# A change to a kernel

A Trainium2 kernel in raw Bass. Each change is traced through the code before it is run; then its result is given, and at the end why.

## The inputs

From the reference program:

~~~python
D_MODEL = 1024
BATCH = 1
SEQ = 256
DEPTH = 1
RNN_WIDTH = 512
RNN_BLOCKS = 8
RNN_BLOCK = RNN_WIDTH // RNN_BLOCKS
RNN_CONV = 4
RG_C = 8.0
NSA_HEADS = 8
NSA_KV_HEADS = 2
HEAD_DIM = 64
NSA_GROUP = NSA_HEADS // NSA_KV_HEADS
NSA_WIDTH = NSA_HEADS * HEAD_DIM
KV_WIDTH = NSA_KV_HEADS * HEAD_DIM
N_NSA_BRANCHES = 3
CMP_LEN = 32
CMP_STRIDE = 16
CMP_HIDDEN = 128
SEL_LEN = 64
SEL_TOPK = 16
WINDOW = 512
Q_BLOCK = 128
SC_WIDTH = 512
SC_CONV = 3
N_MIXERS = 3
N_GROUPS = 4
EXPERTS_PER_GROUP = 8
N_EXPERTS = N_GROUPS * EXPERTS_PER_GROUP
EXPERT_HIDDEN = 256
TOPK_IN_GROUP = 2
IN_SPLITS = (RNN_WIDTH, RNN_WIDTH, NSA_WIDTH) + (KV_WIDTH,) * 6 + (NSA_HEADS * N_NSA_BRANCHES,) + (SC_WIDTH,) * 3 + (N_MIXERS * D_MODEL,)
IN_WIDTH = sum(IN_SPLITS)
RMS_EPS = 1e-6
NEG_INF = -1e30
FORCE_SCORE = 1e6
kernel_name = 'hybrid_rglru_nsa_shortconv_hmoe'
~~~

The reference program's inputs, by name, type and shape:

~~~text
x: float32 [1, 256, 1024]
mix_norm: float32 [1, 1024]
w_in: float32 [1, 1024, 6936]
rnn_conv_w: float32 [1, 4, 512]
rnn_conv_b: float32 [1, 512]
rg_wa: float32 [1, 8, 64, 64]
rg_ba: float32 [1, 8, 64]
rg_wx: float32 [1, 8, 64, 64]
rg_bx: float32 [1, 8, 64]
rg_lambda: float32 [1, 512]
cmp_pe: float32 [1, 2, 32, 64]
cmp_w1: float32 [1, 2, 2048, 128]
cmp_b1: float32 [1, 2, 128]
cmp_w2: float32 [1, 2, 128, 64]
cmp_b2: float32 [1, 2, 64]
q_norm: float32 [1, 64]
k_norm: float32 [1, 3, 64]
sc_conv_w: float32 [1, 3, 512]
w_rnn_out: float32 [1, 512, 1024]
w_nsa_out: float32 [1, 512, 1024]
w_sc_out: float32 [1, 512, 1024]
w_out: float32 [1, 1024, 1024]
ffn_norm: float32 [1, 1024]
router_group_w: float32 [1, 1024, 4]
router_group_b: float32 [1, 4]
router_expert_w: float32 [1, 1024, 32]
router_expert_b: float32 [1, 32]
exp_w_gate: float32 [1, 32, 1024, 256]
exp_w_up: float32 [1, 32, 1024, 256]
exp_w_down: float32 [1, 32, 256, 1024]
~~~

## The kernel

This version passes the check below. Parts that the changes do not touch are left out, as marked.

~~~python
from contextlib import ExitStack
import numpy as np
import concourse.bass as bass
from concourse import mybir
fp32 = mybir.dt.float32
i32 = mybir.dt.int32
ALU = mybir.AluOpType
ACT = mybir.ActivationFunctionType
AX = mybir.AxisListType
P = 128
S, D = 256, 1024
TT = S // P
KD = D // P
W4 = 512
CT = W4 // P
HD = 64
HEADS, GROUPS = 8, 2
HG = HEADS // GROUPS
NCMP, CL, CS = 15, 32, 16
LP = CL // 2
RNN_TAPS, SC_TAPS = 4, 3
NEG = -1e30
EPS = 1e-6
E, EG = 32, 4
NG = E // EG
F = 256
SLOTS = 32
MAXR = S // SLOTS
RING = 6
SLOT = 4096
CB = 512
C_RX, C_RY, C_Q, C_KC, C_KSL, C_KWN, C_SB, C_SC, C_SH, C_MG = (
    0, 512, 1024, 1536, 1792, 2048, 2328, 2840, 3352, 3864)
KVA = C_KWN - C_KC
KVB = C_SB - C_KWN
BR = (0, 2, 1)
LOADS = (["q", "kva", "kvb", "rx", "cmp", "ry", "sb", "sc", "sh"]
         + [f"{x}{b}" for b in BR for x in ("ga", "gb", "w")] + ["wo0", "wo1"])
LI = {n: i for i, n in enumerate(LOADS)}
UNITS = [(0, 0), (1, 0), (0, 1), (1, 1)]
def fills_of_unit(u):
    tt = UNITS[u][1]
    return [f"pt{u}_{br}{sb}" for br in range(2) for sb in range(tt + 1)] + [f"ptc{u}", f"o{u}"]
FILLS = (["par"] + [f"xT{i}" for i in range(4)] + ["q0", "q1", "kvs", "kc", "vc", "kvw0", "kvw1", "rx0", "rx1",
         "qT0", "qT1", "kTs", "kTw", "hid", "ry0", "ry1", "cmp2", "r0", "r1", "i0", "i1", "kcT",
         "sb0", "sb1", "Sc0", "Sc1", "sc0", "sc1"] + fills_of_unit(0) + ["sh0", "sh1"] + fills_of_unit(1)
         + ["ga0_0", "ga0_1"] + fills_of_unit(2) + ["gb0_0", "gb0_1"] + fills_of_unit(3)
         + [f"p0_{i}" for i in range(4)]
         + [f"{x}{b}_{i}" for b in BR[1:] for x, m in (("ga", 2), ("gb", 2), ("p", 4)) for i in range(m)]
         + [f"mT{i}" for i in range(4)] + [f"wo{i}" for i in range(4)]
         + ["x2T0", "x2T1", "rl0", "x2T2", "x2T3", "rl1", "pos"])
FI = {n: i for i, n in enumerate(FILLS)}
LAST_USE = {"q": "q1", "kva": "vc", "kvb": "kvw1", "rx": "rx1", "cmp": "hid", "ry": "ry1", "sb": "sb1", "sc": "sc1",
            "sh": "sh1", "wo0": "wo3", "wo1": "wo3"}
for _b in BR:
    LAST_USE.update({f"ga{_b}": f"ga{_b}_1", f"gb{_b}": f"gb{_b}_1", f"w{_b}": f"p{_b}_3"})
ROWS, _at = {}, 0
for _n, _k in (("cw", 16), ("cb", 4), ("sw", 12), ("ba", 4), ("bx", 4), ("lam", 4), ("b1", 2), ("qn", 1),
               ("kn", 3), ("pe", 32)):
    ROWS[_n] = _at
    _at += _k
NROWS = _at
KR = 36
def trunk(nc, x, mix_norm, w_in, rnn_conv_w, rnn_conv_b, rg_wa, rg_ba, rg_wx, rg_bx, rg_lambda,
# ... lines 65 to 69 left out
    with ctx:
        def sb(name, shape, dt=fp32):
            return ctx.enter_context(nc.sbuf_tensor(name, shape, dt))
        def sem(name):
            return ctx.enter_context(nc.semaphore(name))
        ring = sb("ring", [P, RING, SLOT])
        xT = sb("xT", [P, KD, S])
        tok = sb("tok", [P, TT, D])
        yT = sb("yT", [P, 3, CT, S])
        gate = sb("gate", [P, 4, CB])
        pcol = sb("pcol", [P, NROWS])
        ident = sb("ident", [P, P])
# ... lines 82 to 94 left out
        small = sb("small", [P, P])
# ... lines 96 to 98 left out
        a_att = sb("a_att", [P, 9216 + 320])
        def part(area, at, shape):
            n = int(np.prod(shape))
            v = area[:, at:at + n]
            names = "abcd"[:len(shape)]
            return v.rearrange(f"p ({' '.join(names)}) -> p {' '.join(names)}", **dict(zip(names, shape)))
        CTS = CT * S
# ... lines 106 to 108 left out
        ig = part(a_rnn, 3 * CTS + 16, (CT, S))
        rr = part(a_rnn, 4 * CTS + 16, (CT, S))
        root = part(a_rnn, 0, (CT, S))
        zp = part(a_sc, 0, (CT, S + 4))
        scc = part(a_sc, CTS + 16, (CT, S))
        q_sb = part(a_att, 0, (TT, W4))
        kvs = part(a_att, 1024, (TT, 256))
        kvw = part(a_att, 1536, (TT, 256))
        qT = part(a_att, 2048, (CT, S))
        kT = part(a_att, 3072, (2, GROUPS, S))
        s_sb = part(a_att, 4096, (2, HG, S))
        pT = part(a_att, 6144, (2, TT, HG, P))
        pTc = part(a_att, 8192, (P,))
        pc = part(a_att, 8320, (TT, HEADS, 32))
        cmpT = part(a_att, 8832, (GROUPS, 16))
        kcd = part(a_att, 8864, (GROUPS, P))
        ngs = part(a_att, 9120, (TT, 24))
        coef = part(a_att, 9168, (4, 16))
        l_sb = part(a_att, 9232, (2, HG))
        nm = part(a_att, 9240, (2, HG))
        ssq = part(a_att, 9248, (TT, 12))
        sq12 = part(a_att, 9280, (TT, 12))
        prow = part(a_att, 4096, (P,))
        kcv = part(a_att, 4096, (2, GROUPS, S))
        sqs = part(a_att, 5120, (TT, W4))
        kd = part(a_att, 5120, (2, TT, GROUPS, P))
        cx = part(a_att, 6144, (2, LP, GROUPS * NCMP))
        hid = part(a_att, 7104, (2, GROUPS * NCMP))
        kc_sb = part(a_att, 7168, (GROUPS, HD))
        kc_sq = part(a_att, 7296, (GROUPS, HD))
        vbd = tok[:, 0, 0:GROUPS * HG * HD].rearrange("p (g h d) -> p g h d", g=GROUPS, h=HG)
        gain = part(a_sc, CTS + 16, (D,))
        x1 = part(a_rnn, 0, (TT, D))
# ... lines 142 to 155 left out
        psum = ctx.enter_context(nc.psum_tensor("psum", [P, 8, 512], fp32))
        def bank(n):
            return psum[:, FI[n] % 4, :]
        def bank3(n, a, b):
            return bank(n)[:, 0:a * b].rearrange("p (a b) -> p a b", a=a)
        s_ps = [psum[:, b:b + 2, :].rearrange("p a (h s) -> p h a s", h=2) for b in (4, 6)]
        y_ps = psum[:, 0:4, :]
        xo = psum[:, 4:6, :]
        h_ps = psum[:, 6, :]
        t_ps = psum[:, 7, :]
        slot_full = [sem(f"slot_full{i}") for i in range(RING)]
        bank_full = sem("bank_full")
        bank_free = [sem(f"bank_free{i}") for i in range(4)]
        x_loaded = [sem(f"x_loaded{t}") for t in range(TT)]
        gain_loaded, rows_loaded, small_loaded, x_again = map(sem, (
            "gain_loaded", "rows_loaded", "small_loaded", "x_again"))
        consts, pads = sem("consts"), sem("pads")
        dve_chain, act_chain, pool_chain = sem("dve_chain"), sem("act_chain"), sem("pool_chain")
        x_squares, x_mean, x_root, x_normed = map(sem, ("x_squares", "x_mean", "x_root", "x_normed"))
        qk_mean, qk_root, qk_normed = map(sem, ("qk_mean", "qk_root", "qk_normed"))
        lam_ready, lam_exp, lru_scale = map(sem, ("lam_ready", "lam_exp", "lru_scale"))
        u_ready, r_tanh, th_ready, negth_ready, root_ready = map(sem, (
            "u_ready", "r_tanh", "th_ready", "negth_ready", "root_ready"))
        cx_ready, kc_mean, kc_root, kc_normed = map(sem, ("cx_ready", "kc_mean", "kc_root", "kc_normed"))
        sc_shifted, sc_exped, pc_ready = map(sem, ("sc_shifted", "sc_exped", "pc_ready"))
        scores_full, scores_maxed, scores_exped, probs_ready = map(sem, (
            "scores_full", "scores_maxed", "scores_exped", "probs_ready"))
        y_rnn_ready, y_sc_ready, merged_ready = map(sem, ("y_rnn_ready", "y_sc_ready", "merged_ready"))
        x1_ready, x2_squares, x2_mean, x2_root, x2_normed = map(sem, (
            "x1_ready", "x2_squares", "x2_mean", "x2_root", "x2_normed"))
        g_shifted, g_exped, m_shifted, m_exped, picks_ready, rounds_ready = map(sem, (
            "g_shifted", "g_exped", "m_shifted", "m_exped", "picks_ready", "rounds_ready"))
        kpair_done, down_done, gather_done, hotT_done, hT_done, scatter_done = map(sem, (
            "kpair_done", "down_done", "gather_done", "hotT_done", "hT_done", "scatter_done"))
        hot_ready, hotw_ready, silu_done, h_ready, hT_copied, hotT_copied = map(sem, (
            "hot_ready", "hotw_ready", "silu_done", "h_ready", "hT_copied", "hotT_copied"))
        xg_act, xg_dve, o_act, o_dve, y_ready, stored = map(sem, (
            "xg_act", "xg_dve", "o_act", "o_dve", "y_ready", "stored"))
        def copies(name):
            return 2 if name in ("cmp",) else 1
        def slot_count(name):
            i = LI[name]
            return 16 * sum(copies(LOADS[j]) for j in range(i % RING, i + 1, RING))
        NL = len(LOADS)
        MS = [(NL + j) % RING for j in range(RING)]
        MBASE = [16 * sum(copies(LOADS[j]) for j in range(s, NL, RING)) for s in MS]
        def slot(name):
            return ring[:, LI[name] % RING, :]
        def full(eng, name):
            eng.wait_ge(bank_full, FI[name] + 1)
        def freed(ins, name):
            ins.then_inc(bank_free[FI[name] % 4], 1)
        def bc(ap, shape):
            return ap.to_broadcast(shape)
# ... lines 210 to 215 left out
        def _(sp):
            def columns(name, c0, n):
                dst = slot(name)[:, 0:KD * n].rearrange("p (k n) -> p k n", k=KD)
                sp.dma_start(dst, win_v[:, :, c0:c0 + n]).then_inc(slot_full[LI[name] % RING], 16)
            def whole(name, w):
                dst = slot(name)[:, :].rearrange("p (k n) -> p k n", k=CT)
                sp.dma_start(dst, w[0].rearrange("(k p) n -> p k n", p=P)).then_inc(slot_full[LI[name] % RING], 16)
            def reuse(i):
                if i >= RING:
                    full(sp, LAST_USE[LOADS[i - RING]])
            for i, name in enumerate(LOADS):
                reuse(i)
                if name == "q":
                    columns(name, C_Q, CB)
                elif name == "kva":
                    columns(name, C_KC, KVA)
                elif name == "kvb":
                    columns(name, C_KWN, KVB)
                elif name == "cmp":
                    for kv in range(2):
                        dst = slot(name)[:, kv * LP * P:(kv + 1) * LP * P].rearrange("p (l n) -> p l n", l=LP)
                        sp.dma_start(dst, cmp_w1[0, kv].rearrange("(l p) n -> p l n", p=P)
                                     ).then_inc(slot_full[i % RING], 16)
                elif name in ("rx", "ry", "sb", "sc", "sh"):
# ... lines 240 to 242 left out
                elif name[0:2] == "wo":
                    dst = slot(name)[:, :].rearrange("p (k n) -> p k n", k=KD)
                    sp.dma_start(dst, w_out[0].rearrange("(k p) n -> p k n", p=P)[:, :, int(name[2]) * CB:][:, :, 0:CB]
                                 ).then_inc(slot_full[i % RING], 16)
                else:
                    whole(name, (w_rnn_out, w_nsa_out, w_sc_out)[int(name[1])])
            def experts(g, j):
                s = MS[j]
                if j < 4:
                    dst = ring[:, s, :].rearrange("p (m e n) -> p m e n", m=2, e=EG)
                    for m, w in enumerate((wg_v, wu_v)):
                        src = w[g][:, :, j * 2 * F:(j + 1) * 2 * F] if isinstance(g, int) else \
                            w[bass.ds(g, 1), :, :, j * 2 * F:(j + 1) * 2 * F].rearrange("g p e n -> p (g e) n")
                        sp.dma_start(dst[:, m], src).then_inc(slot_full[s], 16)
                else:
                    dst = ring[:, s, :].rearrange("p (e c n) -> p e c n", e=EG, c=2)
                    for c in range(2):
                        lo = (j - 4) * CB
                        src = wd_v[g][:, :, c, lo:lo + CB] if isinstance(g, int) else \
                            wd_v[bass.ds(g, 1), :, :, c, lo:lo + CB].rearrange("g p e n -> p (g e) n")
                        sp.dma_start(dst[:, :, c, :], src).then_inc(slot_full[s], 16)
            for j in range(6):
                reuse(NL + j)
                experts(0, j)
            def regroup(g, it):
                for j in range(6):
                    if j < 4:
                        sp.wait_ge(kpair_done, it * 4 + (j - 3))
                    else:
                        sp.wait_ge(down_done, it * 2 + (j - 5))
                    experts(g, j)
            with sp.Fori(1, NG) as g:
                regroup(g, g)
            sp.wait_ge(rounds_ready, 1)
            nr = sp.value_load(nrounds[0:1, 0:1], min_val=1, max_val=MAXR)
            with sp.If(nr > 1):
                with sp.Fori(1, nr) as r:
                    with sp.Fori(0, NG) as g:
                        regroup(g, r * NG + g)
            sp.end_ifs()
            for i in range(4):
                sp.wait_ge(y_ready, i + 1)
                t, hf = i // 2, i % 2
                sp.dma_start(out[0, t * P:(t + 1) * P, hf * CB:(hf + 1) * CB], y_sb[:, t, hf * CB:(hf + 1) * CB]
                             ).then_inc(stored, 16)
            sp.wait_ge(stored, 64)
        @block.gpsimd
        def _(pool):
            g = nc.gpsimd
            n = [0]
            def step(ins):
                n[0] += 1
                ins.then_inc(pool_chain, 1)
            def settle():
                pool.wait_ge(pool_chain, n[0])
            step(g.memset(prow[:], 0.0))
            step(g.memset(ident[:], 0.0))
            step(g.memset(tri[:], 1.0))
            step(g.memset(cmask[:], 0.0))
            step(g.memset(nmask[:], 0.0))
            step(g.memset(ngany[:], 1.0))
            settle()
            def rows(name, src, c0=0, c1=P):
                r = ROWS[name]
                g.dma_start(prow[r:r + src.shape[0], c0:c1], src).then_inc(rows_loaded, 16)
            rows("cw", rnn_conv_w[0].rearrange("a (c p) -> (a c) p", p=P))
            rows("cb", rnn_conv_b.rearrange("a (c p) -> (a c) p", p=P))
            rows("sw", sc_conv_w[0].rearrange("a (c p) -> (a c) p", p=P))
            rows("ba", rg_ba[0].rearrange("(c h) i -> c (h i)", h=2))
            rows("bx", rg_bx[0].rearrange("(c h) i -> c (h i)", h=2))
            rows("lam", rg_lambda.rearrange("a (c p) -> (a c) p", p=P))
            rows("b1", cmp_b1[0])
            for c in (0, HD):
                rows("qn", q_norm, c, c + HD)
                rows("kn", k_norm[0], c, c + HD)
            rows("pe", cmp_pe[0].rearrange("v (l j) d -> (v l) (j d)", j=2))
            step(g.affine_select(out=ident[:], in_=ident[:], compare_op=ALU.not_equal, fill=1.0, base=0,
                                 pattern=[[-1, P]], channel_multiplier=1))
            step(g.affine_select(out=cmask[:, P:], in_=cmask[:, P:], compare_op=ALU.is_ge, fill=NEG, base=0,
                                 pattern=[[-1, P]], channel_multiplier=1))
            step(g.affine_select(out=nmask[:], in_=nmask[:], compare_op=ALU.is_ge, fill=NEG, base=1 - CL,
                                 pattern=[[P, TT], [-CS, NCMP]], channel_multiplier=1))
            step(g.affine_select(out=ngany[:], in_=ngany[:], compare_op=ALU.is_ge, fill=0.0, base=1 - CL,
                                 pattern=[[P, TT]], channel_multiplier=1))
            step(g.affine_select(out=tri[:], in_=tri[:], compare_op=ALU.is_gt, fill=0.0, base=0,
                                 pattern=[[1, P]], channel_multiplier=-1))
            step(g.memset(ones[:], 1.0))
            step(g.iota(iot[:], pattern=[[1, SLOTS]], base=0, channel_multiplier=0, allow_small_or_imprecise_dtypes=True))
            step(g.iota(desc[:], pattern=[[-1, E]], base=E, channel_multiplier=0, allow_small_or_imprecise_dtypes=True))
            step(g.iota(thr[:], pattern=[[SLOTS, MAXR]], base=0, channel_multiplier=0, allow_small_or_imprecise_dtypes=True))
            settle()
            g.memset(rxp[:, :, 0:3], 0.0).then_inc(consts, 1)
            step(g.memset(wbd[:], 0.0))
            settle()
            for i, w in enumerate((rg_wa, rg_wx)):
                for hh in range(2):
# ... lines 339 to 345 left out
            g.dma_start(rb[:, 4:KR], router_expert_b[0].partition_broadcast(P)).then_inc(small_loaded, 16)
            g.memset(zp[:, :, 0:2], 0.0).then_inc(pads, 1)
            full(pool, "xT3")
            g.memset(vbd[:], 0.0).then_inc(pads, 1)
            g.memset(pc[:], 0.0).then_inc(pads, 1)
        N_ROWDMA, N_SMALLDMA = 12, 10
        @block.scalar
        def _(act):
            a = nc.scalar
            for t in range(TT):
                act.dma_start(tok[:, t, :], x[0, t * P:(t + 1) * P, :]).then_inc(x_loaded[t], 16)
            act.dma_start(gain[:], mix_norm[0].partition_broadcast(P)).then_inc(gain_loaded, 16)
            for t in range(TT):
                act.wait_ge(x_loaded[t], 16)
                a.activation(xT[:, 4 * t:4 * t + 4, :].rearrange("p k s -> p (k s)"), tok[:, t, :], ACT.Square,
                             accum_out=small[:, t:t + 1]).then_inc(x_squares, 1)
            act.wait_ge(x_mean, 1)
            a.activation(small[:, 4:6], small[:, 2:4], ACT.Sqrt).then_inc(x_root, 1)
            act.wait_ge(lam_ready, 1)
            a.activation(small[:, 24:28], small[:, 20:24], ACT.Exp).then_inc(lam_exp, 1)
            for i in (0, 2):
                full(act, f"xT{i}")
                freed(a.copy(xT[:, 4 * (i % 2):4 * (i % 2) + 4, (i // 2) * P:(i // 2 + 1) * P],
                             bank3(f"xT{i}", 4, P)), f"xT{i}")
            for t in range(TT):
                full(act, f"q{t}")
                freed(a.copy(q_sb[:, t, :], bank(f"q{t}")), f"q{t}")
            full(act, "kvs")
            freed(a.copy(kvs[:], bank3("kvs", 2, 256)), "kvs")
            for i, name in enumerate(("kc", "vc")):
                full(act, name)
                freed(a.copy(kcv[:, i], bank3(name, 2, S)), name)
            for t in range(TT):
                name = f"kvw{t}"
                full(act, name)
                a.activation(ngs[:, t, :], bank(name)[:, 256:280], ACT.Tanh, scale=0.5)
                freed(a.copy(kvw[:, t, :], bank(name)[:, 0:256]), name)
            act.wait_ge(consts, 1)
            for i in range(2):
                full(act, f"rx{i}")
                freed(a.copy(rxp[:, 2 * i:2 * i + 2, 3:3 + S], bank3(f"rx{i}", 2, S)), f"rx{i}")
            act.wait_ge(qk_mean, 1)
            a.activation(sq12[:], ssq[:], ACT.Sqrt).then_inc(qk_root, 1)
            full(act, "hid")
            for kv in range(2):
                ins = a.activation(hid[:, kv, :], bank("hid")[:, kv * 32:kv * 32 + 30], ACT.Gelu_apprx_tanh,
                                   bias=pcol[:, ROWS["b1"] + kv:ROWS["b1"] + kv + 1])
            freed(ins, "hid")
            for i in range(2):
# ... lines 395 to 397 left out
            a.activation(small[0:NCMP, 70:72], small[0:NCMP, 68:70], ACT.Sqrt).then_inc(kc_root, 1)
            act.wait_ge(lru_scale, 1)
            for gname, dst, col in (("r", rg, 40), ("i", ig, 44)):
                for i in range(2):
                    name = f"{gname}{i}"
# ... lines 403 to 418 left out
            def exps(n):
                tt = UNITS[n][1]
                w = P * (tt + 1)
                for br in range(2):
                    act.wait_ge(scores_maxed, 2 * n + br + 1)
                    for hh in range(HG):
                        ins = a.activation(s_sb[:, br, hh, 0:w], s_sb[:, br, hh, 0:w], ACT.Exp,
                                           bias=nm[:, br, hh:hh + 1], accum_out=l_sb[:, br, hh:hh + 1])
                    ins.then_inc(scores_exped, 1)
            def turned(n):
                tt = UNITS[n][1]
                for sbk in range(tt + 1):
                    name = f"pt{n}_0{sbk}"
                    full(act, name)
                    freed(a.copy(pT[:, 0, sbk], bank3(name, HG, P)), name)
                full(act, f"ptc{n}")
                freed(a.copy(pTc[:], bank(f"ptc{n}")[:, 0:P]), f"ptc{n}")
            def output(n):
                g, tt = UNITS[n]
                full(act, f"o{n}")
                freed(a.copy(yT[:, 1, 2 * g:2 * g + 2, tt * P:(tt + 1) * P], bank3(f"o{n}", 2, P)), f"o{n}")
            exps(0)
            act.wait_ge(sc_shifted, 1)
            a.activation(pc[:, :, :, 0:NCMP], pc[:, :, :, 0:NCMP], ACT.Exp).then_inc(sc_exped, 1)
            for i in range(2):
                full(act, f"sc{i}")
                freed(a.copy(scc[:, 2 * i:2 * i + 2, :], bank3(f"sc{i}", 2, S)), f"sc{i}")
            def gates(b, half):
                if b != BR[0]:
                    last = f"p{BR[BR.index(b) - 1]}_{2 * half + 1}"
                    act.wait_ge(bank_free[FI[last] % 4], FI[last] // 4 + 1)
                for t in range(TT):
                    name = f"g{'ab'[half]}{b}_{t}"
                    full(act, name)
                    freed(a.activation(gate[:, 2 * half + t, :], bank(name), ACT.Tanh, scale=0.5), name)
# ... lines 454 to 486 left out
            act.wait_ge(g_shifted, 1)
            a.activation(rt[:, 1, :, 0:4], rt[:, 0, :, 0:4], ACT.Exp).then_inc(g_exped, 1)
            act.wait_ge(m_shifted, 1)
            a.activation(rs[:, 8, :], rs[:, 7, :], ACT.Exp).then_inc(m_exped, 1)
            act.wait_ge(gather_done, 1)
            a.copy(xg[:, 0:4, :], xo[:, 0, :].rearrange("p (k s) -> p k s", k=4)).then_inc(xg_act, 1)
# ... lines 493 to 504 left out
        def _(dve):
            v = nc.vector
            n = [0]
            last = [None]
            def do(ins):
                n[0] += 1
                ins.then_inc(dve_chain, 1)
                last[0] = (dve_chain, n[0])
            def signal(ins, s, value):
                ins.then_inc(s, 1)
                last[0] = (s, value)
            def free(ins, name):
                freed(ins, name)
                last[0] = (bank_free[FI[name] % 4], FI[name] // 4 + 1)
            def settle():
                dve.wait_ge(*last[0])
            def chain(ins):
                do(ins)
                settle()
            def col(name, i=0, rows=slice(0, P)):
                return pcol[rows, ROWS[name] + i:ROWS[name] + i + 1]
            full(dve, "par")
            free(v.tensor_copy(pcol[:], bank("par")[:, 0:NROWS]), "par")
            dve.wait_ge(x_squares, 2)
            signal(v.tensor_scalar(small[:, 2:4], small[:, 0:2], 1.0 / D, EPS, ALU.mult, ALU.add), x_mean, 1)
            settle()
            lam = pcol[:, ROWS["lam"]:ROWS["lam"] + CT]
            chain(v.tensor_scalar(small[:, 16:20], lam, -1.0, None, ALU.mult))
            signal(v.tensor_tensor(small[:, 20:24], small[:, 16:20], lam, ALU.min), lam_ready, 1)
            do(v.tensor_scalar(small[:, 40:44], pcol[:, ROWS["ba"]:ROWS["ba"] + CT], 0.5, None, ALU.mult))
            do(v.tensor_scalar(small[:, 44:48], pcol[:, ROWS["bx"]:ROWS["bx"] + CT], 0.5, None, ALU.mult))
            do(v.tensor_scalar(small[:, 60:61], col("qn"), HD ** -0.5, None, ALU.mult))
            dve.wait_ge(x_root, 1)
            chain(v.reciprocal(small[:, 6:8], small[:, 4:6]))
            dve.wait_ge(gain_loaded, 16)
            for t in range(TT):
                signal(v.scalar_tensor_tensor(tok[:, t, :], tok[:, t, :], small[:, 6 + t:7 + t], gain[:],
                                              ALU.mult, ALU.mult), x_normed, t + 1)
            dve.wait_ge(lam_exp, 1)
            z, w, w2_, acc = (small[:, c:c + CT] for c in (24, 28, 32, 36))
            chain(v.tensor_scalar(w, z, 2.0, None, ALU.add))
            chain(v.reciprocal(w, w))
            chain(v.tensor_tensor(w, w, z, ALU.mult))
            chain(v.tensor_tensor(w2_, w, w, ALU.mult))
            chain(v.tensor_scalar(acc, w2_, 1.0 / 17, None, ALU.mult))
            for k in (15, 13, 11, 9, 7, 5, 3):
                chain(v.scalar_tensor_tensor(acc, acc, 1.0 / k, w2_, ALU.add, ALU.mult))
            chain(v.scalar_tensor_tensor(acc, acc, 1.0, w, ALU.add, ALU.mult))
            chain(v.tensor_scalar(small[:, 16:20], small[:, 16:20], 0.0, -2.0, ALU.max, ALU.mult))
            signal(v.scalar_tensor_tensor(small[:, 48:52], acc, -4.0, small[:, 16:20], ALU.mult, ALU.add), lru_scale, 1)
            for i in (1, 3):
                full(dve, f"xT{i}")
                free(v.tensor_copy(xT[:, 4 * (i % 2):4 * (i % 2) + 4, (i // 2) * P:(i // 2 + 1) * P],
                                   bank3(f"xT{i}", 4, P)), f"xT{i}")
            def wait_freed(eng, name):
                eng.wait_ge(bank_free[FI[name] % 4], FI[name] // 4 + 1)
            wait_freed(dve, "q1")
            heads = q_sb[:].rearrange("p t (h d) -> p (t h) d", d=HD)
            chain(v.tensor_tensor(sqs[:], q_sb[:], q_sb[:], ALU.mult))
            chain(v.tensor_reduce(ssq[:, :, 0:8], sqs[:].rearrange("p t (h d) -> p t h d", d=HD), AX.X, ALU.add))
            wait_freed(dve, "kvw1")
            for i, kk in enumerate((kvs, kvw)):
                chain(v.tensor_tensor(sqs[:, :, 0:P], kk[:, :, 0:P], kk[:, :, 0:P], ALU.mult))
                chain(v.tensor_reduce(ssq[:, :, 8 + 2 * i:10 + 2 * i],
                                      sqs[:, :, 0:P].rearrange("p t (h d) -> p t h d", d=HD), AX.X, ALU.add))
            signal(v.tensor_scalar(ssq[:], ssq[:], 1.0 / HD, EPS, ALU.mult, ALU.add), qk_mean, 1)
            chain(v.tensor_scalar(ngs[:], ngs[:], 0.5, 0.5, ALU.mult, ALU.add))
            for kv in range(2):
                for j in range(2):
                    r = slice(j * HD, (j + 1) * HD)
                    for hi in range(2):
                        src = kcv[r, kv].rearrange("p g (m l j) -> p j l g m", m=CS, j=2)[:, j, :, :, hi:hi + NCMP]
                        lo = hi * 8
                        pe = pcol[r, ROWS["pe"] + kv * LP + lo:ROWS["pe"] + kv * LP + lo + 8]
                        ins = v.tensor_tensor(
                            cx[r, kv, lo:lo + 8, :].rearrange("p l (g n) -> p l g n", g=GROUPS), src,
                            bc(pe.unsqueeze(2).unsqueeze(3), [HD, 8, GROUPS, NCMP]), ALU.add)
                        if kv == 1 and j == 1 and hi == 1:
                            signal(ins, cx_ready, 1)
                        else:
                            do(ins)
            dve.wait_ge(qk_root, 1)
            chain(v.reciprocal(sq12[:], sq12[:]))
            hv = q_sb[:].rearrange("p t (h d) -> p t h d", d=HD)
            do(v.tensor_tensor(hv, hv, bc(sq12[:, :, 0:HEADS].unsqueeze(3), [P, TT, HEADS, HD]), ALU.mult))
            for br, kk in enumerate((kvs, kvw)):
                for j in range(2):
                    c = HEADS + 2 * br
# ... lines 593 to 599 left out
            for t in range(TT):
                full(dve, f"qT{t}")
                free(v.tensor_scalar(qT[:, :, t * P:(t + 1) * P], bank3(f"qT{t}", CT, P), small[:, 60:61], None,
                                     ALU.mult), f"qT{t}")
            for i, name in enumerate(("kTs", "kTw")):
                full(dve, name)
                free(v.tensor_scalar(kT[:, i], bank3(name, GROUPS, S), col("kn", 1 + i), None, ALU.mult), name)
            wait_freed(dve, "rx1")
            for k in range(RNN_TAPS):
                for ct in range(CT):
                    src = rxp[:, ct, k:k + S]
                    wk = col("cw", k * CT + ct)
                    if k == 0:
                        ins = v.tensor_scalar(u[:, ct, :], src, wk, col("cb", ct), ALU.mult, ALU.add)
                    else:
                        ins = v.scalar_tensor_tensor(u[:, ct, :], src, wk, u[:, ct, :], ALU.mult, ALU.add)
                    if k == RNN_TAPS - 1 and ct == CT - 1:
                        signal(ins, u_ready, 1)
                    else:
                        do(ins)
                settle()
            def maxima(n):
                tt = UNITS[n][1]
                w = P * (tt + 1)
                for br in range(2):
                    dve.wait_ge(scores_full, 2 * n + br + 1)
                    if n:
                        full(dve, f"ptc{n - 1}")
                    chain(v.tensor_tensor(s_sb[:, br].rearrange("p (h a) s -> p h a s", a=2)[:, :, :, 0:w],
                                          s_ps[br][:, :, :, 0:w],
                                          bc(cmask[:, 2 * P - w:2 * P].unsqueeze(1).unsqueeze(1), [P, 2, 2, w]), ALU.add))
                    signal(v.tensor_reduce(nm[:, br, :], s_sb[:, br, :, 0:w], AX.X, ALU.max, negate=True),
                           scores_maxed, 2 * n + br + 1)
            def probs(n):
                g, tt = UNITS[n]
                w = P * (tt + 1)
                for br in range(2):
                    dve.wait_ge(scores_exped, 2 * n + br + 1)
                    chain(v.reciprocal(l_sb[:, br, :], l_sb[:, br, :]))
                    gb = ngs[:, tt, :].rearrange("p (h b) -> p h b", b=3)[:, g * HG:(g + 1) * HG, br + 1]
                    chain(v.tensor_tensor(l_sb[:, br, :], l_sb[:, br, :], gb, ALU.mult))
                    signal(v.tensor_tensor(s_sb[:, br, :, 0:w], s_sb[:, br, :, 0:w],
                                           bc(l_sb[:, br, :].unsqueeze(2), [P, HG, w]), ALU.mult),
                           probs_ready, 2 * n + br + 1)
            def turned(n):
                tt = UNITS[n][1]
                for sbk in range(tt + 1):
                    name = f"pt{n}_1{sbk}"
                    full(dve, name)
                    free(v.tensor_copy(pT[:, 1, sbk], bank3(name, HG, P)), name)
            dve.wait_ge(small_loaded, 16 * N_SMALLDMA)
            dve.wait_ge(pads, 3)
            full(dve, "cmp2")
            kv2 = bank("cmp2")[0:NCMP, 0:256].rearrange("p (v g d) -> p v g d", v=2, g=GROUPS)
# ... lines 654 to 797 left out
            def rtv(i, m=E):
                return rt[:, i, :, 0:m]
            def wide(ap, m):
                return bc(ap.unsqueeze(2), [P, TT, m])
            def first(values, top, m, key, dst):
                chain(v.tensor_tensor(rtv(key, m), values, wide(rs[:, top, :], m), ALU.is_equal))
                chain(v.tensor_tensor(rtv(key, m), rtv(key, m), bc(desc[:, 0:m].unsqueeze(1), [P, TT, m]), ALU.mult))
                chain(v.tensor_reduce(rs[:, 11, :], rtv(key, m), AX.X, ALU.max))
                chain(v.tensor_tensor(rtv(dst, m), rtv(key, m), wide(rs[:, 11, :], m), ALU.is_equal))
# ... lines 807 to 815 left out
            def by_group(ap):
                return ap.rearrange("p t (g e) -> p t g e", g=4)
# ... lines 818 to 851 left out
            def one_hot(c, value):
                signal(v.tensor_tensor(hot[:], bc(iot[:].unsqueeze(1).unsqueeze(1), [P, TT, EG, SLOTS]),
                                       bc(posx[:, :, c].unsqueeze(3), [P, TT, EG, SLOTS]), ALU.is_equal),
                       hot_ready, value)
            def one_hot_weighted(c, value):
                settle()
                signal(v.tensor_tensor(hotw[:], hot[:], bc(combx[:, :, c].unsqueeze(3), [P, TT, EG, SLOTS]), ALU.mult),
                       hotw_ready, value)
# ... lines 860 to 886 left out
        def _(pe):
            t_ = nc.tensor
            def open_(name):
                n = FI[name]
                if n >= 4:
                    pe.wait_ge(bank_free[n % 4], n // 4)
            def close(ins, name):
                ins.then_inc(bank_full, 1)
            def wait_freed(name):
                pe.wait_ge(bank_free[FI[name] % 4], FI[name] // 4 + 1)
            def loaded(name):
                pe.wait_ge(slot_full[LI[name] % RING], slot_count(name))
            def view(name, k, n):
                return slot(name)[:, 0:k * n].rearrange("p (k n) -> p k n", k=k)
            def by_tokens(name, w, t, c0, n, dst=None, k_n=KD, lhs=None):
                lhs = xT if lhs is None else lhs
                dst = bank(name)[:, 0:n] if dst is None else dst
                for k in range(k_n):
                    ins = t_.matmul(dst, lhs[:, k, t * P:(t + 1) * P], w[:, k, c0:c0 + n], start=k == 0, stop=k == k_n - 1)
                return ins
            def by_channels(w, cols, dst):
                for k in range(KD):
                    ins = t_.matmul(dst, w[:, k, cols], xT[:, k, :], start=k == 0, stop=k == KD - 1)
                return ins
            def channel_block(load, names):
                loaded(load)
                w = view(load, KD, CB)
                for i, name in enumerate(names):
                    open_(name)
                    for c in range(2):
                        ct = 2 * i + c
                        ins = by_channels(w, slice(ct * P, (ct + 1) * P), bank(name)[:, c * S:(c + 1) * S])
                    close(ins, name)
            pe.wait_ge(consts, 1)
            pe.wait_ge(rows_loaded, 16 * N_ROWDMA)
            open_("par")
            close(t_.transpose(bank("par")[:, 0:P], prow[:, :], ident[:, :]), "par")
            def turn_tokens(names, ready=None):
                for i, name in names:
                    t, k0 = i // 2, 4 * (i % 2)
                    if ready is not None:
                        ready(i)
                    open_(name)
                    for k in range(4):
                        ins = t_.transpose(bank(name)[:, k * P:(k + 1) * P], tok[:, t, (k0 + k) * P:(k0 + k + 1) * P],
                                           ident[:, :])
                    close(ins, name)
            turn_tokens([(i, f"xT{i}") for i in range(4)], lambda i: pe.wait_ge(x_normed, i // 2 + 1))
            for i in range(4):
                wait_freed(f"xT{i}")
            loaded("q")
            for t in range(TT):
                open_(f"q{t}")
                close(by_tokens(f"q{t}", view("q", KD, CB), t, 0, CB), f"q{t}")
            loaded("kva")
            kva = view("kva", KD, KVA)
            open_("kvs")
            for t in range(TT):
                ins = by_tokens("kvs", kva, t, 256, 256, bank("kvs")[:, t * 256:(t + 1) * 256])
            close(ins, "kvs")
            for i, name in enumerate(("kc", "vc")):
                open_(name)
                for g in range(GROUPS):
                    c0 = i * P + g * HD
                    for k in range(KD):
                        for j in range(2):
                            ins = t_.matmul(bank(name)[j * HD:(j + 1) * HD, g * S:(g + 1) * S], kva[:, k, c0:c0 + HD],
                                            xT[:, k, :], start=k == 0, stop=k == KD - 1)
                close(ins, name)
            loaded("kvb")
            for t in range(TT):
                open_(f"kvw{t}")
                close(by_tokens(f"kvw{t}", view("kvb", KD, KVB), t, 0, KVB), f"kvw{t}")
            channel_block("rx", ["rx0", "rx1"])
            pe.wait_ge(qk_normed, 1)
            for t in range(TT):
                open_(f"qT{t}")
                for c in range(CT):
                    ins = t_.transpose(bank(f"qT{t}")[:, c * P:(c + 1) * P], q_sb[:, t, c * P:(c + 1) * P], ident[:, :])
                close(ins, f"qT{t}")
            for br, name in enumerate(("kTs", "kTw")):
                open_(name)
                for g in range(GROUPS):
                    for t in range(TT):
                        ins = t_.transpose(bank(name)[:, g * S + t * P:g * S + (t + 1) * P], kd[:, br, t, g, :],
                                           ident[:, :])
                close(ins, name)
            loaded("cmp")
            pe.wait_ge(cx_ready, 1)
            open_("hid")
            w1 = slot("cmp")[:, :].rearrange("p (v l n) -> p v l n", v=2, l=LP)
            for kv in range(2):
                for lp in range(LP):
                    ins = t_.matmul(bank("hid")[:, kv * 32:kv * 32 + 30], w1[:, kv, lp, :], cx[:, kv, lp, :],
                                    start=lp == 0, stop=lp == LP - 1)
            close(ins, "hid")
            def scores(n):
                g, tt = UNITS[n]
                w = P * (tt + 1)
                for br in range(2):
                    if n:
                        pe.wait_ge(scores_maxed, 2 * n + br - 1)
                    for hh in range(HG):
                        hd = g * HG + hh
                        r = slice((hd % 2) * HD, (hd % 2 + 1) * HD)
                        ins = t_.matmul(s_ps[br][:, hh // 2, hh % 2, 0:w], qT[r, hd // 2, tt * P:(tt + 1) * P], kT[r, br, g, 0:w],
                                        start=True, stop=True)
                    ins.then_inc(scores_full, 1)
# ... lines 995 to 1069 left out
            def gates(b, half):
                name = f"g{'ab'[half]}{b}"
                loaded(name)
                for t in range(TT):
                    open_(f"{name}_{t}")
                    close(by_tokens(f"{name}_{t}", view(name, KD, CB), t, 0, CB), f"{name}_{t}")
            def product(b):
                loaded(f"w{b}")
                for i in range(4):
                    half, t = i // 2, i % 2
                    name = f"p{b}_{i}"
                    open_(name)
                    close(by_tokens(name, view(f"w{b}", CT, D), t, half * CB, CB, k_n=CT, lhs=yT[:, b]), name)
# ... lines 1083 to 1118 left out
            A = rt[:, 9]
# ... lines 1120 to 1124 left out
            def gather(value):
                pe.wait_ge(hot_ready, value)
                hv = hot[:].rearrange("p t e s -> p t (e s)")
                for b in range(2):
                    for k in range(4):
                        for t in range(TT):
                            ins = t_.matmul(xo[:, b, k * P:(k + 1) * P], tok[:, t, (4 * b + k) * P:(4 * b + k + 1) * P],
                                            hv[:, t, :], start=t == 0, stop=t == TT - 1)
                    ins.then_inc(gather_done, 1)
# ... lines 1134 to 1184 left out
NAMES = ['x', 'mix_norm', 'w_in', 'rnn_conv_w', 'rnn_conv_b', 'rg_wa', 'rg_ba', 'rg_wx', 'rg_bx', 'rg_lambda',
# ... lines 1186 to 1189 left out
def kernel(**inputs):
# ... lines 1191 to 1194 left out
    for name in NAMES:
        a = np.ascontiguousarray(inputs[name])
        arrays[f"in_{name}"] = a
        args.append(nc.dram_tensor(f"in_{name}", a.shape, mybir.dt.from_np(a.dtype), kind="ExternalInput").ap())
    args.append(nc.dram_tensor("out_0", (1, S, D), fp32, kind="ExternalOutput").ap())
# ... lines 1200 to 1203 left out
~~~

## The check

Each version is built for the chip and then run in the instruction-level simulator with its race detector on. The run must end, and the outputs must be finite and agree with the reference within bounds. A version can fail by a data race, a semaphore race, a deadlock, NaN or inf, wrong values, a read of memory that it has not written, or a refusal by the build. The simulator fills memory that was never written with NaN and refuses most reads of bytes that still belong to an earlier tile.

## Change 1, to the kernel above

~~~diff
--- before.py
+++ after.py
@@ -41,7 +41,7 @@
 def fills_of_unit(u):
     tt = UNITS[u][1]
     return [f"pt{u}_{br}{sb}" for br in range(2) for sb in range(tt + 1)] + [f"ptc{u}", f"o{u}"]
-FILLS = (["par"] + [f"xT{i}" for i in range(4)] + ["q0", "q1", "kvs", "kc", "vc", "kvw0", "kvw1", "rx0", "rx1",
+FILLS = ([f"xT{i}" for i in range(4)] + ["q0", "q1", "kvs", "kc", "vc", "kvw0", "kvw1", "par", "rx0", "rx1",
          "qT0", "qT1", "kTs", "kTw", "hid", "ry0", "ry1", "cmp2", "r0", "r1", "i0", "i1", "kcT",
          "sb0", "sb1", "Sc0", "Sc1", "sc0", "sc1"] + fills_of_unit(0) + ["sh0", "sh1"] + fills_of_unit(1)
          + ["ga0_0", "ga0_1"] + fills_of_unit(2) + ["gb0_0", "gb0_1"] + fills_of_unit(3)
@@ -128,7 +128,7 @@
         nm = part(a_att, 9240, (2, HG))
         ssq = part(a_att, 9248, (TT, 12))
         sq12 = part(a_att, 9280, (TT, 12))
-        prow = part(a_att, 4096, (P,))
+        prow = part(a_att, 8192, (P,))
         kcv = part(a_att, 4096, (2, GROUPS, S))
         sqs = part(a_att, 5120, (TT, W4))
         kd = part(a_att, 5120, (2, TT, GROUPS, P))
@@ -169,7 +169,7 @@
         x_loaded = [sem(f"x_loaded{t}") for t in range(TT)]
         gain_loaded, rows_loaded, small_loaded, x_again = map(sem, (
             "gain_loaded", "rows_loaded", "small_loaded", "x_again"))
-        consts, pads = sem("consts"), sem("pads")
+        ident_ready, consts, pads = sem("ident_ready"), sem("consts"), sem("pads")
         dve_chain, act_chain, pool_chain = sem("dve_chain"), sem("act_chain"), sem("pool_chain")
         x_squares, x_mean, x_root, x_normed = map(sem, ("x_squares", "x_mean", "x_root", "x_normed"))
         qk_mean, qk_root, qk_normed = map(sem, ("qk_mean", "qk_root", "qk_normed"))
@@ -223,6 +223,8 @@
             def reuse(i):
                 if i >= RING:
                     full(sp, LAST_USE[LOADS[i - RING]])
+            for t in range(TT):
+                sp.dma_start(tok[:, t, :], x[0, t * P:(t + 1) * P, :]).then_inc(x_loaded[t], 16)
             for i, name in enumerate(LOADS):
                 reuse(i)
                 if name == "q":
@@ -295,8 +297,11 @@
                 ins.then_inc(pool_chain, 1)
             def settle():
                 pool.wait_ge(pool_chain, n[0])
+            step(g.memset(ident[:], 0.0))
+            settle()
+            g.affine_select(out=ident[:], in_=ident[:], compare_op=ALU.not_equal, fill=1.0, base=0,
+                            pattern=[[-1, P]], channel_multiplier=1).then_inc(ident_ready, 1)
             step(g.memset(prow[:], 0.0))
-            step(g.memset(ident[:], 0.0))
             step(g.memset(tri[:], 1.0))
             step(g.memset(cmask[:], 0.0))
             step(g.memset(nmask[:], 0.0))
@@ -316,8 +321,6 @@
                 rows("qn", q_norm, c, c + HD)
                 rows("kn", k_norm[0], c, c + HD)
             rows("pe", cmp_pe[0].rearrange("v (l j) d -> (v l) (j d)", j=2))
-            step(g.affine_select(out=ident[:], in_=ident[:], compare_op=ALU.not_equal, fill=1.0, base=0,
-                                 pattern=[[-1, P]], channel_multiplier=1))
             step(g.affine_select(out=cmask[:, P:], in_=cmask[:, P:], compare_op=ALU.is_ge, fill=NEG, base=0,
                                  pattern=[[-1, P]], channel_multiplier=1))
             step(g.affine_select(out=nmask[:], in_=nmask[:], compare_op=ALU.is_ge, fill=NEG, base=1 - CL,
@@ -352,8 +355,6 @@
         @block.scalar
         def _(act):
             a = nc.scalar
-            for t in range(TT):
-                act.dma_start(tok[:, t, :], x[0, t * P:(t + 1) * P, :]).then_inc(x_loaded[t], 16)
             act.dma_start(gain[:], mix_norm[0].partition_broadcast(P)).then_inc(gain_loaded, 16)
             for t in range(TT):
                 act.wait_ge(x_loaded[t], 16)
@@ -361,8 +362,6 @@
                              accum_out=small[:, t:t + 1]).then_inc(x_squares, 1)
             act.wait_ge(x_mean, 1)
             a.activation(small[:, 4:6], small[:, 2:4], ACT.Sqrt).then_inc(x_root, 1)
-            act.wait_ge(lam_ready, 1)
-            a.activation(small[:, 24:28], small[:, 20:24], ACT.Exp).then_inc(lam_exp, 1)
             for i in (0, 2):
                 full(act, f"xT{i}")
                 freed(a.copy(xT[:, 4 * (i % 2):4 * (i % 2) + 4, (i // 2) * P:(i // 2 + 1) * P],
@@ -380,6 +379,8 @@
                 full(act, name)
                 a.activation(ngs[:, t, :], bank(name)[:, 256:280], ACT.Tanh, scale=0.5)
                 freed(a.copy(kvw[:, t, :], bank(name)[:, 0:256]), name)
+            act.wait_ge(lam_ready, 1)
+            a.activation(small[:, 24:28], small[:, 20:24], ACT.Exp).then_inc(lam_exp, 1)
             act.wait_ge(consts, 1)
             for i in range(2):
                 full(act, f"rx{i}")
@@ -523,35 +524,15 @@
                 settle()
             def col(name, i=0, rows=slice(0, P)):
                 return pcol[rows, ROWS[name] + i:ROWS[name] + i + 1]
-            full(dve, "par")
-            free(v.tensor_copy(pcol[:], bank("par")[:, 0:NROWS]), "par")
             dve.wait_ge(x_squares, 2)
             signal(v.tensor_scalar(small[:, 2:4], small[:, 0:2], 1.0 / D, EPS, ALU.mult, ALU.add), x_mean, 1)
             settle()
-            lam = pcol[:, ROWS["lam"]:ROWS["lam"] + CT]
-            chain(v.tensor_scalar(small[:, 16:20], lam, -1.0, None, ALU.mult))
-            signal(v.tensor_tensor(small[:, 20:24], small[:, 16:20], lam, ALU.min), lam_ready, 1)
-            do(v.tensor_scalar(small[:, 40:44], pcol[:, ROWS["ba"]:ROWS["ba"] + CT], 0.5, None, ALU.mult))
-            do(v.tensor_scalar(small[:, 44:48], pcol[:, ROWS["bx"]:ROWS["bx"] + CT], 0.5, None, ALU.mult))
-            do(v.tensor_scalar(small[:, 60:61], col("qn"), HD ** -0.5, None, ALU.mult))
             dve.wait_ge(x_root, 1)
             chain(v.reciprocal(small[:, 6:8], small[:, 4:6]))
             dve.wait_ge(gain_loaded, 16)
             for t in range(TT):
                 signal(v.scalar_tensor_tensor(tok[:, t, :], tok[:, t, :], small[:, 6 + t:7 + t], gain[:],
                                               ALU.mult, ALU.mult), x_normed, t + 1)
-            dve.wait_ge(lam_exp, 1)
-            z, w, w2_, acc = (small[:, c:c + CT] for c in (24, 28, 32, 36))
-            chain(v.tensor_scalar(w, z, 2.0, None, ALU.add))
-            chain(v.reciprocal(w, w))
-            chain(v.tensor_tensor(w, w, z, ALU.mult))
-            chain(v.tensor_tensor(w2_, w, w, ALU.mult))
-            chain(v.tensor_scalar(acc, w2_, 1.0 / 17, None, ALU.mult))
-            for k in (15, 13, 11, 9, 7, 5, 3):
-                chain(v.scalar_tensor_tensor(acc, acc, 1.0 / k, w2_, ALU.add, ALU.mult))
-            chain(v.scalar_tensor_tensor(acc, acc, 1.0, w, ALU.add, ALU.mult))
-            chain(v.tensor_scalar(small[:, 16:20], small[:, 16:20], 0.0, -2.0, ALU.max, ALU.mult))
-            signal(v.scalar_tensor_tensor(small[:, 48:52], acc, -4.0, small[:, 16:20], ALU.mult, ALU.add), lru_scale, 1)
             for i in (1, 3):
                 full(dve, f"xT{i}")
                 free(v.tensor_copy(xT[:, 4 * (i % 2):4 * (i % 2) + 4, (i // 2) * P:(i // 2 + 1) * P],
@@ -569,6 +550,15 @@
                                       sqs[:, :, 0:P].rearrange("p t (h d) -> p t h d", d=HD), AX.X, ALU.add))
             signal(v.tensor_scalar(ssq[:], ssq[:], 1.0 / HD, EPS, ALU.mult, ALU.add), qk_mean, 1)
             chain(v.tensor_scalar(ngs[:], ngs[:], 0.5, 0.5, ALU.mult, ALU.add))
+            full(dve, "par")
+            free(v.tensor_copy(pcol[:], bank("par")[:, 0:NROWS]), "par")
+            settle()
+            lam = pcol[:, ROWS["lam"]:ROWS["lam"] + CT]
+            chain(v.tensor_scalar(small[:, 16:20], lam, -1.0, None, ALU.mult))
+            signal(v.tensor_tensor(small[:, 20:24], small[:, 16:20], lam, ALU.min), lam_ready, 1)
+            do(v.tensor_scalar(small[:, 40:44], pcol[:, ROWS["ba"]:ROWS["ba"] + CT], 0.5, None, ALU.mult))
+            do(v.tensor_scalar(small[:, 44:48], pcol[:, ROWS["bx"]:ROWS["bx"] + CT], 0.5, None, ALU.mult))
+            do(v.tensor_scalar(small[:, 60:61], col("qn"), HD ** -0.5, None, ALU.mult))
             for kv in range(2):
                 for j in range(2):
                     r = slice(j * HD, (j + 1) * HD)
@@ -618,6 +608,18 @@
                     else:
                         do(ins)
                 settle()
+            dve.wait_ge(lam_exp, 1)
+            z, w, w2_, acc = (small[:, c:c + CT] for c in (24, 28, 32, 36))
+            chain(v.tensor_scalar(w, z, 2.0, None, ALU.add))
+            chain(v.reciprocal(w, w))
+            chain(v.tensor_tensor(w, w, z, ALU.mult))
+            chain(v.tensor_tensor(w2_, w, w, ALU.mult))
+            chain(v.tensor_scalar(acc, w2_, 1.0 / 17, None, ALU.mult))
+            for k in (15, 13, 11, 9, 7, 5, 3):
+                chain(v.scalar_tensor_tensor(acc, acc, 1.0 / k, w2_, ALU.add, ALU.mult))
+            chain(v.scalar_tensor_tensor(acc, acc, 1.0, w, ALU.add, ALU.mult))
+            chain(v.tensor_scalar(small[:, 16:20], small[:, 16:20], 0.0, -2.0, ALU.max, ALU.mult))
+            signal(v.scalar_tensor_tensor(small[:, 48:52], acc, -4.0, small[:, 16:20], ALU.mult, ALU.add), lru_scale, 1)
             def maxima(n):
                 tt = UNITS[n][1]
                 w = P * (tt + 1)
@@ -917,10 +919,7 @@
                         ct = 2 * i + c
                         ins = by_channels(w, slice(ct * P, (ct + 1) * P), bank(name)[:, c * S:(c + 1) * S])
                     close(ins, name)
-            pe.wait_ge(consts, 1)
-            pe.wait_ge(rows_loaded, 16 * N_ROWDMA)
-            open_("par")
-            close(t_.transpose(bank("par")[:, 0:P], prow[:, :], ident[:, :]), "par")
+            pe.wait_ge(ident_ready, 1)
             def turn_tokens(names, ready=None):
                 for i, name in names:
                     t, k0 = i // 2, 4 * (i % 2)
@@ -957,6 +956,10 @@
             for t in range(TT):
                 open_(f"kvw{t}")
                 close(by_tokens(f"kvw{t}", view("kvb", KD, KVB), t, 0, KVB), f"kvw{t}")
+            pe.wait_ge(consts, 1)
+            pe.wait_ge(rows_loaded, 16 * N_ROWDMA)
+            open_("par")
+            close(t_.transpose(bank("par")[:, 0:P], prow[:, :], ident[:, :]), "par")
             channel_block("rx", ["rx0", "rx1"])
             pe.wait_ge(qk_normed, 1)
             for t in range(TT):
~~~

### Trace

1. The hunks in order.
 - `FILLS`: `par` goes from index 0 to just before `rx0`.
 - `prow` moves from `a_att` 4096 to 8192.
 - New semaphore `ident_ready`.
 - SP now issues the two `x` loads into `tok`, with `x_loaded[t]`.
 - Pool builds `ident` first; the old `ident` affine step and memset go.
 - ACT loses the `x` loads, and its Exp for `lam_exp` moves after the `kvw` copies.
 - DVE moves the `pcol` copy and lambda preparation after the `ngs` update, and the log series after the convolution.
 - PE waits on `ident_ready` first; the `consts` and `rows_loaded` waits and the `par` transpose move after `kvw1`.

2. Fill numbers. New: xT0..3 = 0..3, q0 4, q1 5, kvs 6, kc 7, vc 8, kvw0 9, kvw1 10, par 11, rx0 12. Before, kvw1 was 11 and rx0 12, so every index from rx0 on is unchanged. PE closes xT0..3, q0, q1, kvs, kc, vc, kvw0, kvw1, par, rx0 in that program order, and `bank_full` is one count, so `full(name)` still means that fill. PE matmuls complete in order, by the Trainium skill's TensorE page.

3. Bank reuse by hand.
 - q0 (4) waits `bank_free[0]` >= 1, from the ACT copy of xT0.
 - kc (7) waits `bank_free[3]` >= 1, from the DVE copy of xT3.
 - vc (8) waits bank 0 >= 2, from q0.
 - kvw1 (10) waits bank 2 >= 2, from kvs.
 - par (11) waits bank 3 >= 2, from kc.
 - rx0 waits bank 0 >= 3, from vc; rx1 bank 1 >= 3, from kvw0.
 - qT0 (14) waits bank 2 >= 3, from kvw1; qT1 (15) bank 3 >= 3, from par.
 Each increment is forced before the next fill of its bank opens, though ACT and DVE alternate on bank 3, so each value has one meaning.

4. Can the new `prow` be overwritten or clash? It spans 8192..8319. `pT` is 6144 + 2048 = 8192, ending there; `pc` starts at 8320; `kcv` is 4096..5119, `sqs` and `kd` 5120..6143, `cx` 6144..7103, `kc_sq` ends at 7424. Only `pTc` shares the columns. Its writer waits `full(act, "ptc0")`, far after the `par` fill in PE order, so the transpose has read `prow`. The old place would now collide with `kcv`, written at the kc copy before `par`; the move removes that. Views in the omitted declaration lines cannot be examined.

5. Pool start. `ident` memset is chain 1, and settle waits 1. The affine increments `ident_ready` only. Then prow 2, tri 3, cmask 4, nmask 5, ngany 6; settle waits 6 before any row DMA writes `prow`. The affine on `ident` has no later printed Pool reader, and PE, its user, waits `ident_ready`. Row DMAs: cw, cb, sw, ba, bx, lam, b1 = 7, qn/kn twice = 4, pe = 1, total 12 = `N_ROWDMA`. The memset fills all 128 rows, so the full transpose reads nothing unwritten.

6. The first PE reads need `ident` and normalised `tok`: `ident_ready` and `x_normed`. Dropping `consts` from the front loses no other operand of `turn_tokens`. The `par` transpose keeps both its waits.

7. `x` loads on SP: `x_loaded[t]` gets 16 from its own DMA, and ACT waits 16 before Square. DVE reads `tok` after `x_squares` 2, so the data has landed transitively. SP puts these before any `reuse` wait, so nothing blocks them.

8. Does Pool's `vbd` memset in `tok` come too early now that `full(pool, "xT3")` means 4 rather than 5? Four closes are xT0..xT3, all of the `tok` transposes of that phase. The DVE normalising of tile 0 preceded them. The reader set is complete.

9. DVE front. With `par` removed, the first operation is on `small[:, 0:2]` after `x_squares` 2. `settle` waits `x_mean` 1. `reciprocal` waits `x_root`, and the chained result feeds the normalising. `wait_freed(dve, "q1")` is `bank_free[1]` >= 2: xT1, q1. `wait_freed(dve, "kvw1")` is `bank_free[2]` >= 3: xT2, kvs, kvw1. ACT is strict FIFO, so kcv and kvw0 copies are earlier.

10. Is `pcol` read too soon after its copy? `free` sets `last` to (`bank_free[3]`, 3), reached by xT3, kc, par, and the added `settle()` waits for it. Lambda, `ba`, `bx`, `qn` reads and the `pe` operand of `cx` all follow. ACT's `b1` bias is read after `hid`, whose PE fill waited `cx_ready`, a later DVE increment. Conv weights come later on DVE.

11. `small[:, 60:61]` is written by `do`, no immediate settle. Its reader is the qT evacuation; between them is `chain(v.reciprocal(sq12...))`, whose dve_chain count includes it. `small[:, 40:48]` is used by ACT after `lru_scale` 1, incremented behind many chained DVE steps. `small[:, 16:20]` was chained and is read again much later; ACT's read of 20:24 precedes `lam_exp`, and the series writes 16..19, 28..39 and 48..51, none of them ACT operands before `lru_scale` in the printed lines.

12. Cycle search. ACT after kvw1 waits `lam_ready`. That needs DVE past `wait_freed(kvw1)` (ACT already did it), then `full(par)`. PE's par needs kc freed by ACT, done, plus `consts` and row DMAs, which Pool gives with no printed dependence on ACT or DVE. Its later `full(pool, "xT3")` follows `consts`. Then ACT does Exp, copies rx0 and rx1, and takes `qk_mean`, already signalled. DVE meanwhile waits `qk_root`, which ACT gives after rx1; PE fills rx without waiting for DVE beyond fill 11. PE then waits `qk_normed`, from DVE after `qk_root`. No loop.

13. The later half. DVE waits `rx1` freed, convolves, signals `u_ready`, settles, and waits `lam_exp`, issued by ACT before rx0. `lru_scale` is signalled before DVE's cmp2 section. ACT waits for kc's mean before `lru_scale`, and DVE needs nothing from ACT's later code to finish the series. The chain closes.

14. Does SP reload a ring slot early? "sb" (6) waits `full(q1)` = 6, "sc" `full(vc)` = 9, "sh" `full(kvw1)` = 11; each is the last PE reader of its slot under the new count.

15. Legality: no new operand form; the `par` transpose writes 128 columns of bank 3, whose kc copy is complete.

16. Weighing: no printed place gives a race, a stale read or a cycle. The riskiest new access is the late `pcol` copy and its immediate use, closed by the added `settle()`; next is `prow` at 8192, closed by `full(act, "ptc0")`. Residual risk lies in omitted aliases. The forecast is a pass.

Verdict before the run: it passes the check (chance of passing: 90 in 100).

### Result

The version passed the check.

## Why change 1 passed

A near version failed with a data race:

~~~text
RaceCondition: Single-core race (core 0)
READ(pcol) without proper synchronization with prior op WRITE(pcol) which is DVE instruction #15, but this READ is only synchronized with DVE instructions through #14.
Prior Instruction I-573 : DVE TensorCopy wait:S[bank_full]>=12 out=[dt.float32@pcol_set:[[82, 128], [1, 82]]] in=[dt.float32@psum_set+1536:[[4096, 128], [1, 82]]]  update:S[bank_free3]++1
[cut]
~~~

From that version to this one:

~~~diff
--- before.py
+++ after.py
@@ -553,4 +553,5 @@
             full(dve, "par")
             free(v.tensor_copy(pcol[:], bank("par")[:, 0:NROWS]), "par")
+            settle()
             lam = pcol[:, ROWS["lam"]:ROWS["lam"] + CT]
             chain(v.tensor_scalar(small[:, 16:20], lam, -1.0, None, ALU.mult))
~~~

The easiest place to break was the moved `pcol` copy. In the earlier kernel, `free(v.tensor_copy(pcol[:], ...), "par")` was followed by the `x_mean` instruction and its `settle()`, so a wait on a later DVE instruction covered the copy before `lam` was read. The move leaves that wait behind and puts the copy directly before `tensor_scalar(small[:, 16:20], lam, ...)`.

The near version lacked only the added `settle()`. DVE instructions up to the copy are `x_mean`, one reciprocal, two normalisings, two `xT` copies, two for `q_sb`, four for `kvs`/`kvw`, `qk_mean`, `ngs` and the copy: 15. The message names the copy as #15, on `bank_full>=12`, and says the reader is covered only through #14, the chained `ngs` update. The reading instruction is cut; it is likely the first `lam` operation.

`free` sets `last` to (`bank_free[3]`, 3). That count needs xT3, kc and par, so `settle()` waits for this copy. The rule comes from the message, and the Trainium skill's VectorE page agrees: its pipeline drain does not make a same-engine read-after-write safe.

Among the printed views, the moved `prow` at 8192..8319 shares columns only with `pTc`, written after `full(act, "ptc0")`.

The trace in hindsight. Step 10 decided it: it asks whether `pcol` is read too soon, computes `bank_free[3]` at 3 and closes on the added `settle()`, which is exactly what the near run tests. The bank counts, `prow` spans, 12 row DMAs and ring thresholds 6, 9 and 11 recount correctly. Steps 12 and 13 rest partly on left-out lines: where `qk_normed` is signalled, what ACT waits before `lru_scale`, and what Pool does between `consts` and `full(pool, "xT3")`. The pass settles for the simulator that no cycle arises there and that no omitted alias of the `prow` columns clashes. It settles nothing about timing on a chip, which was not run.

To carry over. When a same-engine producer is moved next to its reader, find which later semaphore wait covered the pair at the old place, and check that a wait on the producer or on a later compute instruction of that engine, or an explicit drain, stands between them at the new one.
